# A change to a kernel

A Trainium2 kernel in Tile. Each change is traced through the code before it is run; then its result is given, and at the end why.

## The inputs

From the reference program:

~~~python
D_MODEL = 1024
BATCH = 1
SEQ = 512
DEPTH = 2
GRID_W = 64
CTX_LEN = 256
HEAD_DIM = 64
ROPE_THETA = 10000.0
Q_BLOCK = 128
EPS = 1e-6
B_WIDTH = D_MODEL // 4
B_GROUPS = 4
B_GROUP_DIM = B_WIDTH // B_GROUPS
POOL_WINDOWS = (2, 4, 8, 16)
A_WIDTH = D_MODEL - B_WIDTH
A_Q_HEADS = A_WIDTH // HEAD_DIM
A_KV_HEADS = A_Q_HEADS // 3
A_GROUP = A_Q_HEADS // A_KV_HEADS
A_KV_WIDTH = A_KV_HEADS * HEAD_DIM
A_IN_WIDTH = A_WIDTH + 2 * A_KV_WIDTH + B_WIDTH
D_CH = D_MODEL // 4
C_QK_DIM = HEAD_DIM
C_V_DIM = 2 * HEAD_DIM
C_WIDTH = D_MODEL - D_CH
C_HEADS = C_WIDTH // C_V_DIM
CONV_WIDTH = 31
C_IN_WIDTH = 3 * C_WIDTH + 2 * D_CH
FFN_HIDDEN = -(-8 * D_MODEL // (3 * 256)) * 256
ALPHA = (2.0 * DEPTH) ** 0.25
BETA = (8.0 * DEPTH) ** -0.25
F32 = jnp.float32
RET_HEADS = 4
RET_HEAD_DIM = D_MODEL // 2 // RET_HEADS
RET_VALUE_DIM = D_MODEL // 2 // RET_HEADS
RET_CHUNK = 128
RET_WIDTH = RET_HEADS * RET_VALUE_DIM
WIN_Q_HEADS = 8
WIN_KV_HEADS = 2
WINDOW = 128
N_GROUPS = 4
def setup_inputs(seed=0):
    out = dict(first_inputs(seed))
    for name, value in second_inputs(seed + 1).items():
        if name != "x":
            out[name + "_2"] = value
    return out
def setup_inputs(seed=0):
    import zlib
    import numpy as np
    out = dict(_drawn_inputs(seed))
    spreads = {}
    factors = {'ctx': 2.786,
     'ab_q_gain': 8.0,
     'ab_k_gain': 8.0,
     'ab_pool_scale': 7.62,
     'cd_lambda_q1': 3.876,
     'cd_lambda_k1': 8.0,
     'cd_lambda_q2': 8.0,
     'cd_lambda_k2': 8.0,
     'cd_subln_gain': 6.868,
     'cd_conv_b': 8.0,
     'cd_conv_ln_g': 8.0,
     'cd_conv_ln_b': 25.54,
     'ada_b': 3.278,
     'ret_gn_gain_2': 7.971,
     'sink_logit_2': 21.692,
     'router_coarse_b_2': 20.701,
     'router_fine_b_2': 7.745}
    for name, (base, spread) in spreads.items():
        noise = np.random.default_rng([zlib.crc32(name.encode()), seed]).standard_normal(out[name].shape)
        drawn = base * np.exp(spread * noise) if base else spread * noise
        out[name] = jnp.asarray(drawn.astype(out[name].dtype))
    for name, factor in factors.items():
        out[name] = (out[name] * factor).astype(out[name].dtype)
    return out
~~~

## The kernel

This version passes the check below. Parts that the changes do not touch are left out, as marked.

~~~python
import math
from contextlib import ExitStack
import numpy as np
import concourse.bass as bass
import concourse.tile as tile
from concourse import mybir
from concourse.bass import ds
from concourse._compat import with_exitstack
F32 = mybir.dt.float32
F32R = mybir.dt.float32r
BF16 = mybir.dt.bfloat16
I32 = mybir.dt.int32
# ... lines 13 to 16 left out
P = 128
D = 1024
KB = D // P
N_LAT, N_CTX = 512, 256
# ... lines 21 to 27 left out
N_EXP = 32
# ... lines 29 to 32 left out
def shape_constants():
# ... lines 34 to 42 left out
    row = np.repeat(np.arange(N_LAT // 64, dtype=f), 64)
    col = np.tile(np.arange(64, dtype=f), N_LAT // 64)
    parts = [[], []]
# ... lines 46 to 52 left out
    for d in (128, 64):
        half = d // 2
# ... lines 55 to 61 left out
    for wi, w in enumerate(POOL_WINDOWS):
        for n, t0, tiles in ((N_CTX, 0, 2), (N_LAT, 2, 4)):
# ... lines 64 to 70 left out
            for j in range(tiles):
# ... lines 72 to 80 left out
    d = np.arange(256)
    ang = 2.0 * np.pi * np.outer(d, d) / 256.0
# ... lines 83 to 96 stand in the diff
        if key not in self.pages:
            self.pages[key] = self.K.pg([P, 2, 512] if lat else [P, 4, 256], F32R, "xT")
        return self.pages[key]
    def at(self, part, k, c0, n, nk=1):
        if c0 >= N_CTX:
            v = self.page(part, k, c0)[:, k % 2:k % 2 + nk, c0 - N_CTX:c0 - N_CTX + n]
        else:
            v = self.page(part, k, c0)[:, k % 4:k % 4 + nk, c0:c0 + n]
        return v[:, 0, :] if nk == 1 else v
    @staticmethod
# ... lines 107 to 119 stand in the diff
        return self.per.tile(shape, dt, name=name, tag=name, bufs=1)
    def sm(self, shape, name, dt=F32, bufs=4):
# ... lines 122 to 127 stand in the diff
        return self.ps.tile([P, 1024], F32, name=name, tag="b2", bufs=2)
    def raw(self, src, a, b, eng=None):
        t = self.rawp.tile([P, 2048], F32, name="raw", tag="raw")
        v = t[:, :a * b].rearrange("p (a b) -> p a b", a=a)
        (eng or self.nc.sync).dma_start(v, src)
        return v
    def bc_row(self, row_ap, n, name, scale=None):
# ... lines 135 to 137 left out
        if scale is not None:
# ... lines 139 to 147 left out
    def split(self, src, shape, name="w", lo_eng=None):
        nc = self.nc
        hi, lo = self.pg(shape, F32R, name + "h"), self.pg(shape, F32R, name + "l")
        nc.scalar.activation(hi, src, AF.Copy)
        (lo_eng or nc.vector).tensor_sub(lo, src, hi.bitcast(F32))
        return hi, lo
# ... lines 154 to 158 left out
    def evac_hilo(self, hi, lo, ps, scale=None):
# ... lines 160 to 166 left out
    def put_cat(self, cat, k0, nk, c0, ps, scale=None):
# ... lines 168 to 176 left out
        nc, I = self.nc, self.I
# ... lines 178 to 187 left out
        ps = self.b1()
# ... lines 189 to 194 left out
        nc, I = self.nc, self.I
# ... lines 196 to 208 left out
        ps = self.b1()
# ... lines 210 to 217 left out
    def ada_start(self, l):
# ... lines 219 to 221 left out
        self.mrow[l] = self.tc.dram_tile([2, 6 * D], F32, name=f"mrow{l}")
        return [lambda g=g, k=k: self.ada_step(l, g, k) for g in range(3) for k in range(KB)]
    def ada_step(self, l, g, k):
        nc, I = self.nc, self.I
        if k == 0:
            self.ada_ps = self.b1("ada")
        w = self.raw(I["ada_w"][l, k * P:(k + 1) * P, g * 2048:(g + 1) * 2048].rearrange("p (q f) -> p q f", q=4), 4, 512)
        for q in range(4):
            nc.tensor.matmul(self.ada_ps[32 * q:32 * q + 32, :], self.sT[:, k].rearrange("p c r -> p (c r)"),
# ... lines 231 to 237 stand in the diff
                                bass.AP(tensor=row.tensor, offset=row.offset, ap=[[0, 32], [1, 512]]))
        nc.vector.tensor_add(r, self.ada_ps, r)
# ... lines 240 to 252 left out
    def mod_cols(self, l, which, lc, lnkey, name):
        nc = self.nc
        sh, sc = self.mcol(l, 3 * which, lc), self.mcol(l, 3 * which + 1, lc)
# ... lines 256 to 258 left out
        if lnkey is None:
            nc.vector.tensor_scalar(g3, sc, 1.0, None, op0=ALU.add)
# ... lines 261 to 270 left out
    def ln_stats(self, s, eps_col, n=D):
        nc = self.nc
        k = max(1, n // 512)
        st = self.sm([P, k, 6], "lnst")
        for i in range(k):
            w = min(n, 512)
            nc.vector.bn_stats(st[:, i, :], s[:, i * w:(i + 1) * w])
        mv = self.sm([P, 2], "lnmv")
        nc.vector.bn_aggr(mv, st)
        sd = self.sm([P, 3], "lnsd")
# ... lines 281 to 283 left out
    def ln_z(self, x, eps_col):
# ... lines 285 to 287 left out
        z = self.pg([P, D], F32, "z")
        nc.scalar.activation(z, x, AF.Identity, bias=sd[:, 2:3], scale=sd[:, 1:2])
        return z
    def affine(self, eng, x, z, gbc, bbc):
        eng.tensor_mul(x, z, gbc)
        eng.tensor_add(x, x, bbc)
    def to_xT(self, z, c0, G, B, X):
        nc = self.nc
        for h in range(2):
            ps = self.b1("tr")
# ... lines 298 to 304 stand in the diff
                                     bias=B[:, k:k + 1], scale=G[:, k:k + 1])
                nc.vector.tensor_scalar(hf[:, j, :], ps[:, j * P:(j + 1) * P], G[:, k:k + 1], B[:, k:k + 1],
                                        op0=ALU.mult, op1=ALU.add)
            s = X.span(c0)
            for j in range(0, 4, s):
                k = 4 * h + j
                nc.vector.tensor_sub(X.at(1, k, c0, P, s), hf[:, j:j + s, :], X.at(0, k, c0, P, s).bitcast(F32))
    def wparts(self, w2d, c0, n, pool_lo=0):
        kk, per = 2048 // n, 1024 // n
        parts = []
        for u in range(KB // kk):
            r = self.raw(w2d[u * kk * P:(u + 1) * kk * P, c0:c0 + n].rearrange("(k p) f -> p k f", p=P), kk, n)
            for s in range(kk // per):
                hi, lo = self.split(r[:, s * per:(s + 1) * per, :], [P, per, n])
                parts += [(hi[:, j, :], lo[:, j, :]) for j in range(per)]
        return parts
    def proj_tile(self, parts, X, t0, n, name="pj"):
        ps = self.b1(name)
        for k in range(KB):
            self.mm3(ps[:, :n], X.at(0, k, t0, P), X.at(1, k, t0, P), parts[k][0], parts[k][1], k == 0, k == KB - 1)
        return ps[:, :n]
    def proj(self, w2d, c0, n, X, tiles, sink):
        parts = self.wparts(w2d, c0, n)
        for t in tiles:
            sink(t, self.proj_tile(parts, X, t * P, n))
    def out_proj(self, w2d, cat, tiles, x, gbc, after):
        nc = self.nc
        for o in range(2):
            parts = self.wparts(w2d, o * 512, 512)
            for t in tiles:
                ps = self.proj_tile(parts, cat, t * P, 512)
                xs = x[t][:, o * 512:(o + 1) * 512]
# ... lines 337 to 343 stand in the diff
                    after(t)
    def ffn(self, l, X, tiles, first, x, g2, pre, tail):
        nc, I = self.nc, self.I
        w_in, w_out = I["ffn_w_in"][l], I["ffn_w_out"][l]
        npair = FFN // 256
        has_ctx = tiles[0] < 2
        def hpart(H, j, part, c0, n):
            if c0 >= N_CTX:
                return H[1][j][:, part, c0 - N_CTX:c0 - N_CTX + n]
            return H[0][:, j, part, c0:c0 + n]
        def gemm1(pr):
            ra = self.raw(w_in[:, pr * 256:(pr + 1) * 256].rearrange("(k p) f -> p k f", p=P), 8, 256)
            rg = self.raw(w_in[:, FFN + pr * 256:FFN + (pr + 1) * 256].rearrange("(k p) f -> p k f", p=P), 8, 256)
            H = (self.pg([P, 2, 2, 256], F32R, "hc") if has_ctx else None, [None, None])
            chunks = first if pr == 0 else ([(0, N_CTX)] if has_ctx else []) + [(N_CTX, N_LAT)]
            W = {}
            for c0, n in chunks:
                for j in range(2):
                    if j not in W:
                        W[j] = (self.split(rg[:, :, j * P:(j + 1) * P], [P, KB, P]),
                                self.split(ra[:, :, j * P:(j + 1) * P], [P, KB, P]))
                    if c0 >= N_CTX and H[1][j] is None:
                        H[1][j] = self.pg([P, 2, 512], F32R, "hl")
                    ps = self.b2("ag")
                    for o, (wh, wl) in ((512, W[j][0]), (0, W[j][1])):
# ... lines 369 to 375 stand in the diff
                    nc.scalar.activation(hh, sg[:, :n], AF.Copy)
                    nc.vector.tensor_sub(hpart(H, j, 1, c0, n), sg[:, :n], hh.bitcast(F32))
            return H
        def gemm2(pr, H, tail):
            rw = self.raw(w_out[pr * 256:(pr + 1) * 256, :].rearrange("(j p) f -> p j f", p=P), 2, D)
            wp = [self.split(rw[:, j, :].rearrange("p (a f) -> p a f", a=2), [P, 2, 512]) for j in range(2)]
            if pr == npair - 1:
                pre()
            for t in tiles:
                for o in range(2):
                    ps = self.b1("y")
# ... lines 387 to 393 stand in the diff
                if pr == npair - 1:
                    tail(t)
        prev = None
        for pr in range(npair):
            cur = gemm1(pr)
            if prev is not None:
# ... lines 400 to 413 left out
    def rms_heads(self, x, sq, heads):
        nc = self.nc
        nc.gpsimd.tensor_mul(sq, x, x)
        ss = self.sm([P, heads], "ss")
# ... lines 418 to 424 left out
        ps = self.b1("fl")
# ... lines 426 to 462 left out
    def x_src(self, t):
        I = self.I
        return I["ctx"][0, t * P:(t + 1) * P, :] if t < 2 else I["x"][0, (t - 2) * P:(t - 1) * P, :]
    def start0(self):
        nc, tc = self.nc, self.tc
        steps = self.ada_start(0)
        x0 = [self.pg([P, D], F32, "x0") for t in range(6)]
        for t in range(6):
            nc.scalar.dma_start(x0[t], self.x_src(t))
        lat = [self.pg([P, 2, 512], F32, "xr") for _ in range(4)]
        cx = [self.pg([P, 4, 256], F32, "xr") for _ in range(2)]
# ... lines 474 to 483 left out
                        nc.scalar.activation(lat[2 * h + i][:, :, (t - 2) * P:(t - 1) * P],
                                             ps[:, 256 * i:256 * i + 256].rearrange("p (k f) -> p k f", k=2), AF.Copy)
# ... lines 486 to 492 stand in the diff
            for k in range(KB):
                v = cx[k // 4][:, k % 4, :] if lc else lat[k // 2][:, k % 2, :]
                h = X.at(0, k, c0, n)
                nc.scalar.activation(h, v, AF.Identity, bias=B[:, k:k + 1], scale=G[:, k:k + 1])
                nc.vector.tensor_scalar(v, v, G[:, k:k + 1], B[:, k:k + 1], op0=ALU.mult, op1=ALU.add)
                nc.vector.tensor_sub(X.at(1, k, c0, n), v, h.bitcast(F32))
        return X, steps[8:]
    def layer0(self, X, extra):
        nc, I = self.nc, self.I
        extra = list(extra)
        R = [self.pg([P, 16, 64], F32, "R") for _ in range(6)]
# ... lines 504 to 510 stand in the diff
        tab = self.pg([P, 2, 4, 2, 64], F32, "tab")
        for i, g in enumerate((gq, gk)):
# ... lines 513 to 519 left out
        def norm_rot(t):
# ... lines 521 to 523 left out
            for h0, nh, i, g in ((0, 12, 0, gq), (12, 4, 1, gk)):
# ... lines 525 to 538 left out
            return f
        for o in (0, 1, 2):
# ... lines 541 to 547 stand in the diff
            s = 64 * (g % 2)
            nc.gpsimd.dma_start(wpool[s:s + 64, g // 2, s:s + 64], I["ab_w_pool"][0, g])
        for t0, nt in ((0, 2), (2, 4)):
# ... lines 551 to 555 left out
            for b in range(2):
                ps = self.b1("pool")
                for gi in range(2):
                    w = 2 * b + gi
                    for j in range(nt):
                        lo, hi = max(0, j * P - 8), min(n, j * P + 136)
                        o0 = lo - (j * P - 8)
# ... lines 563 to 569 stand in the diff
                self.evac_hilo(cat.at(0, 6 + b, t0 * P, n), cat.at(1, 6 + b, t0 * P, n), ps[:, :n], scale=self.vs[:, b:b + 1])
        def flip_k(kv):
            kT = []
            ks = [self.pg([P, 6, 2, 64], F32R, "ks") for _ in range(2)]
# ... lines 574 to 577 left out
            for v in range(2):
# ... lines 579 to 581 left out
                kT.append(d)
# ... lines 583 to 595 left out
        for hp in range(6):
            for t in range(6):
# ... lines 598 to 621 left out
                for s in range(s_n):
                    for i in range(2):
                        kv = (2 * hp + i) // 3
                        nc.tensor.matmul(ps[64 * i:64 * i + 64, :P], VU(s, 64 * kv, 64), PT[i][:, s, :],
                                         start=(s == 0), stop=(s == s_n - 1))
                self.evac_hilo(cat.at(0, hp, t * P, P), cat.at(1, hp, t * P, P), ps[:, :P])
        while extra:
            extra.pop(0)()
        return cat
    def ln_cb(self, X, GB, gbc, bbc, eps, save=None):
        def f(t):
            z = self.ln_z(self.x[t], eps)
            self.to_xT(z, t * P, *GB[t], X)
            self.affine(self.nc.gpsimd, self.x[t], z, gbc, bbc)
# ... lines 636 to 638 left out
    def first(self):
        nc, I = self.nc, self.I
        X, steps = self.start0()
        self.vec_columns()
        tiles = range(6)
        lc = [1, 1, 0, 0, 0, 0]
        cat = self.layer0(X, steps + self.ada_start(1))
        x = self.x_load(tiles, self.x_src)
        for t in tiles:
            nc.gpsimd.tensor_scalar(x[t], x[t], ALPHA, None, op0=ALU.mult)
        g1 = [self.bc_row(self.mrow[0][c:c + 1, 2 * D:3 * D], D, "g1") for c in range(2)]
# ... lines 650 to 656 stand in the diff
        g2 = [self.bc_row(self.mrow[0][c:c + 1, 5 * D:6 * D], D, "g2") for c in range(2)]
        GB2 = [self.mod_cols(1, 0, c, ("ln2_g", "ln2_b", 0), f"m2{c}") for c in range(2)]
        st = {}
# ... lines 660 to 666 stand in the diff
            if t >= 2:
                self.affine(nc.gpsimd, x[t], z, st["gb"], st["bb"])
                nc.scalar.dma_start(self.x_saved(t), x[t])
        self.ffn(0, X, tiles, ((0, N_CTX), (N_CTX, N_LAT)), x, [g2[c] for c in lc], pre, tail)
        self.dump_x("x_l0")
        cat = self.layer1(st["X"])
        lat = range(2, 6)
        x = self.x_load(lat, self.x_saved)
        g1 = self.bc_row(self.mrow[1][0:1, 2 * D:3 * D], D, "g1")
# ... lines 676 to 689 stand in the diff
            self.affine(nc.gpsimd, x[t], z, st["gb"], st["bb"])
            nc.scalar.dma_start(self.x_saved(t), x[t])
        self.ffn(1, X, lat, ((N_CTX, 256), (N_CTX + 256, 256)), x, [g2] * 6, pre1, tail1)
        self.dump_x("x_l1")
        return st["X"]
    def layer1(self, X):
        nc, I = self.nc, self.I
# ... lines 697 to 719 left out
        U, zT = self.pg([P, 4, 256], F32, "U"), self.pg([P, 2, 512], F32, "zT")
        def s_u(t, ps):
# ... lines 722 to 727 left out
            nc.scalar.activation(zT[:, :, (t - 2) * P:(t - 1) * P], tp[:, 0:256].rearrange("p (b f) -> p b f", b=2), AF.Copy)
        self.proj(w_in, 1024, 512, X, every, s_k1)
# ... lines 730 to 737 stand in the diff
                    V[t] = self.pg([P, 6, P], F32, "V")
                put(V[t][:, 2 * i:2 * i + 2, :], ps.rearrange("p (h f) -> p h f", f=P))
            self.proj(w_in, 1536 + 256 * i, 256, X, every, s_v)
# ... lines 741 to 747 stand in the diff
                ks = self.pg([P, 6, 2, 64], F32R, "ks")
# ... lines 749 to 754 left out
                kT.append(d)
# ... lines 756 to 764 left out
                qT.append(d)
            return qT, kT
        def rows(h, t, qT, kT):
            pr, nms = [], []
            for i in range(2):
                ps = self.b2("sc")
# ... lines 771 to 774 left out
                pr.append(p)
                nms.append(nm)
            w = self.sm([P, 2], "dw")
# ... lines 778 to 782 left out
            for s in range(6):
# ... lines 784 to 789 stand in the diff
            for t in lat:
# ... lines 791 to 798 stand in the diff
            nc.gpsimd.tensor_mul(sq, ot, ot)
            ss = self.sm([P, 6], "oss")
            nc.vector.reduce_sum(ss, sq, axis=AX.X)
            nc.scalar.activation(ss, ss, AF.Sqrt, bias=self.eps[:, 0:1], scale=1.0 / 128.0)
            rs = self.sm([P, 6], "ors")
            nc.vector.reciprocal(rs, ss)
            nc.vector.tensor_mul(ot, ot, rs.unsqueeze(2).to_broadcast([P, 6, P]))
            for h0, nh in ((0, 4), (4, 2)):
                ps = self.b1("ot")
                for j in range(nh):
                    nc.tensor.transpose(ps[:, j * P:(j + 1) * P], ot[:, h0 + j, :], self.ident)
                self.put_cat(cat, h0, nh, t * P, ps[:, :nh * P].rearrange("p (h f) -> p h f", f=P), scale=sg)
# ... lines 811 to 817 stand in the diff
        e = self.sm([P, 4], "lame", bufs=1)
# ... lines 819 to 821 left out
        nc.scalar.activation(e[:, 0:2], e[:, 0:2], AF.Exp)
# ... lines 823 to 830 stand in the diff
            for b in range(2):
                w = self.vs[:, 9 + 2 * j + b:10 + 2 * j + b]
                src, dst, tm = zT[:, b, lo + j - 15:hi + j - 15], cv[:, b, lo:hi], tmp[:, i % 2, lo:hi]
                eng = nc.vector if b else nc.gpsimd
                if i == 0:
                    eng.tensor_scalar(dst, src, w, self.vs[:, 3 + b:4 + b], op0=ALU.mult, op1=ALU.add)
                elif b:
                    nc.vector.scalar_tensor_tensor(dst, src, w, dst, op0=ALU.mult, op1=ALU.add)
# ... lines 839 to 844 stand in the diff
        for t in range(4):
            ps = self.b1("cvt")
            for b in range(2):
                nc.tensor.transpose(ps[:, b * P:(b + 1) * P], cv[:, b, t * P:(t + 1) * P], self.ident)
            mv, sd = self.ln_stats(ps[:, 0:256], 0, 256)
            nc.vector.tensor_scalar(zn[:, t, :], ps[:, 0:256], mv[:, 0:1], sd[:, 1:2], op0=ALU.subtract, op1=ALU.mult)
        for b in range(2):
# ... lines 852 to 858 stand in the diff
            nc.vector.tensor_sub(cat.at(1, 6 + b, N_CTX, N_LAT), y, h.bitcast(F32))
    def decay(self):
        nc, I = self.nc, self.I
        a = I["ret_decay_logit_2"]
        x = self.sm([P, 8], "dlx", bufs=1)
        nc.gpsimd.dma_start(x, bass.AP(tensor=a.tensor, offset=a.offset, ap=[[0, P], [1, 8]]))
        y, w, u, v = (self.sm([P, 8], f"dl{i}", bufs=1) for i in range(4))
# ... lines 866 to 878 left out
        lg = self.sm([P, 8], "dlg", bufs=1)
# ... lines 880 to 893 left out
    def even(self, X):
        nc, I = self.nc, self.I
# ... lines 896 to 907 left out
        sl = I["sink_logit_2"]
# ... lines 909 to 920 left out
        def s_a(dst, scale):
            def f(t, ps):
# ... lines 923 to 929 left out
                for i, d in enumerate(dst):
# ... lines 931 to 935 left out
        def s_g(t, ps):
# ... lines 937 to 943 stand in the diff
            kT, qT = [], []
            for h in range(2):
# ... lines 946 to 952 left out
                kT.append(d)
            qs = [self.pg([P, 8, 2, 64], F32R, "qs") for _ in range(4)]
# ... lines 955 to 964 left out
        def window(t, qT, kT):
# ... lines 966 to 992 left out
            for pair in range(4):
# ... lines 994 to 1009 left out
                c0 = N_CTX + t * P
# ... lines 1011 to 1014 left out
        for i in range(2):
            parts = self.wparts(w_in, 512 + 256 * i, 256)
# ... lines 1017 to 1028 left out
        for h in range(4):
# ... lines 1030 to 1039 left out
            mv = self.sm([P, 4, 2], "gmv")
            for t in range(4):
                st = self.sm([P, 6], "gst")
                nc.vector.bn_stats(st, ps[:, t * P:(t + 1) * P])
                nc.vector.bn_aggr(mv[:, t, :], st)
            sd = self.sm([P, 2, 4], "gsd")
# ... lines 1046 to 1050 left out
        for t in range(4):
            y = Y[t // 2][:, t % 2]
            nc.vector.tensor_mul(y, y, ga[t // 2][:, t % 2, :].rearrange("p (h d) -> p h d", d=P))
            tp = self.b1("yt")
            for h in range(4):
                nc.tensor.transpose(tp[:, h * P:(h + 1) * P], y[:, h, :], self.ident)
            self.put_cat(cat, 0, 4, N_CTX + t * P, tp.rearrange("p (h d) -> p h d", d=P))
        return cat
    def dft_consts(self):
        I = self.I
        u = self.raw(I["c_dft_s"].rearrange("(k p) f -> p k f", p=P), 4, 512)
        s = [self.split(u[:, 2 * i:2 * i + 2, :], [P, 2, 512]) for i in range(2)]
        u = self.raw(I["c_dft_d"].rearrange("(k p) f -> p k f", p=P), 2, 512)
        return s, self.split(u, [P, 2, 512])
# ... lines 1065 to 1071 stand in the diff
                f0 = (2 * g + b) * P
                ps = self.b1("f1")
                for t in range(4):
                    sh, sl = cs_[t // 2]
                    self.mm3(ps, xs[t][0][:, f0:f0 + P], xs[t][1][:, f0:f0 + P], sh[:, t % 2, :], sl[:, t % 2, :], t == 0, t == 3)
                self.evac_hilo(ah[:, b, :], al[:, b, :], ps)
            for b in range(2):
                k = 2 * g + b
                cs, sn = slice(b * P, (b + 1) * P), slice(256 + b * P, 256 + (b + 1) * P)
                pq = self.b2("f2")
                for j in range(2):
# ... lines 1083 to 1091 stand in the diff
                h = X.at(0, k, N_CTX, N_LAT)
                nc.scalar.activation(h, y, AF.Copy)
                nc.gpsimd.tensor_sub(X.at(1, k, N_CTX, N_LAT), y, h.bitcast(F32))
        return X
    def moe_consts(self):
        nc = self.nc
        def io(name, shape, pattern, base, cm, dt=F32):
            t = self.pt(name, shape, dt)
# ... lines 1100 to 1109 left out
    def mix_out(self, l, w, cat):
        I, x, nc = self.I, self.x, self.nc
        self.xTf = [self.pg([P, 2, 512], F32, "xTf") for _ in range(4)]
        self.xg = self.tc.dram_tile([N_LAT, D], F32, name=f"xg{l}")
        G, B = self.col("ln1_gain_2", l), self.col("ln1_bias_2", l)
        gb = self.bc_row(I["ln1_gain_2"][l:l + 1], D, "lng")
        bb = self.bc_row(I["ln1_bias_2"][l:l + 1], D, "lnb")
        def after(t):
# ... lines 1118 to 1131 left out
            xp = self.pg([P, KB, P], F32, "xp")
            nc.scalar.activation(xp, x[t].rearrange("p (f k) -> p k f", k=KB), AF.Copy)
            nc.scalar.dma_start(self.xg[(t - 2) * P:(t - 1) * P, :], xp.rearrange("p k f -> p (k f)"))
        self.out_proj(w, cat, range(2, 6), x, None, after)
    def route(self, l):
        nc, I = self.nc, self.I
        def tl(shape, name, dt=F32):
            return self.small.tile(shape, dt, name=name, tag=name, bufs=1)
        self.posm = tl([P, 4, 32], "posm")
        self.info = tl([P, 4, 32, 6], "info", BF16)
        self.tabf = tl([P, 8], "tabf")
        self.tabi = tl([1, 2, 8], "tabi", I32)
        wr = self.pg([P, KB, 36], F32, "wr")
        nc.gpsimd.dma_start(wr[:, :, 0:4], I["router_coarse_w_2"][l].rearrange("(k p) e -> p k e", p=P))
        nc.gpsimd.dma_start(wr[:, :, 4:36], I["router_fine_w_2"][l].rearrange("(k p) e -> p k e", p=P))
        br = tl([36, 1], "br")
        nc.gpsimd.dma_start(br[0:4], I["router_coarse_b_2"][l:l + 1].rearrange("o e -> e o"))
        nc.gpsimd.dma_start(br[4:36], I["router_fine_b_2"][l:l + 1].rearrange("o e -> e o"))
        ps = self.b1("lg")
        for k in range(KB):
            nc.tensor.matmul(ps[:36, :], wr[:, k, :], self.xTf[k // 2][:, k % 2, :], start=(k == 0), stop=(k == KB - 1))
        lT = self.pg([36, 512], F32, "lT")
        nc.vector.tensor_scalar(lT, ps[:36, :], br, None, op0=ALU.add)
# ... lines 1155 to 1161 stand in the diff
            return a.unsqueeze(2).to_broadcast([P, 4, n])
        def first_max(oh, src, m, n, w):
# ... lines 1164 to 1166 left out
            v = self.sm([P, 4], "fm")
            nc.vector.reduce_max(v, oh, axis=AX.X)
            nc.vector.tensor_tensor(oh, oh, b4(v, n), op=ALU.is_equal)
        ohg, cm, ec = tl([P, 4, 4], "ohg"), tl([P, 4], "cm"), tl([P, 4, 4], "ec")
# ... lines 1171 to 1185 stand in the diff
        ps = self.b1("cnt")
        for t in range(4):
            for u in range(t + 1):
                nc.tensor.matmul(ps[:, t * 32:(t + 1) * 32], self.trib[:, 0 if u == t else 1, :], Mb[:, u, :],
# ... lines 1190 to 1196 stand in the diff
        cnt = tl([P, 32], "cntb")
        nc.vector.tensor_copy(cnt, ps[:, 128:160])
        nc.vector.tensor_mul(T2, M, self.tm)
        nc.vector.tensor_copy(self.info[:, :, :, 5], T2)
        nc.vector.scalar_tensor_tensor(self.info[:, :, :, 0], oh1, 4.0, T2, op0=ALU.mult, op1=ALU.add)
        nc.vector.tensor_scalar(self.info[:, :, :, 1], M, self.pidx, None, op0=ALU.mult)
        nc.vector.tensor_tensor(ec, C, b4(cm, 4), op=ALU.subtract)
        nc.scalar.activation(ec, ec, AF.Exp)
        pg = tl([P, 4], "pg")
        nc.vector.reduce_sum(pg, ec, axis=AX.X)
        nc.vector.reciprocal(pg, pg)
        g = tl([P, 4, 4], "g")
        nc.vector.tensor_sub(g[:, 0], m2, m1)
# ... lines 1210 to 1214 left out
        nc.vector.tensor_mul(oh0, oh0, b4(g[:, 2], 32))
        nc.vector.tensor_mul(oh1, oh1, b4(g[:, 3], 32))
        nc.vector.tensor_add(oh0, oh0, oh1)
        for i in range(3):
            nc.vector.tensor_copy(self.info[:, :, :, 2 + i], oh0)
            if i < 2:
                nc.vector.tensor_sub(oh0, oh0, self.info[:, :, :, 2 + i])
        return cnt
    def overflow_table(self, cnt):
        nc = self.nc
        def tl(shape, name, dt=F32):
            return self.small.tile(shape, dt, name=name, tag=name, bufs=1)
# ... lines 1227 to 1242 left out
    def slots(self, e, xe, off=None):
        nc = self.nc
        sel = self.sm([P, 4, P], "sele", BF16, bufs=2)
        if off is None:
            pe, inf = self.posm[:, :, e:e + 1], self.info[:, :, e, :]
        else:
            pe = self.sm([P, 4, 1], "pe", bufs=1)
            nc.vector.tensor_scalar(pe, self.posm[:, :, ds(e, 1)], off, None, op0=ALU.subtract)
            inf = self.sm([P, 4, 6], "inf", BF16, bufs=1)
            nc.vector.tensor_copy(inf, self.info[:, :, ds(e, 1), :].rearrange("p t o c -> p t (o c)"))
        for t in range(4):
            nc.vector.tensor_scalar(sel[:, t, :], self.iota_s, pe[:, t, :], None, op0=ALU.is_equal)
        ps = self.b1("inf")
        for t in range(4):
            nc.tensor.matmul(ps[:, 0:6], sel[:, t, :], inf[:, t, :], start=(t == 0), stop=(t == 3))
        iv = self.sm([P, 10], "iv")
        nc.vector.tensor_copy(iv[:, 0:6], ps[:, 0:6])
        nc.vector.scalar_tensor_tensor(iv[:, 6:7], iv[:, 5:6], 128.0, iv[:, 1:2], op0=ALU.mult, op1=ALU.add)
        nc.vector.scalar_tensor_tensor(iv[:, 7:8], iv[:, 0:1], 128.0, iv[:, 1:2], op0=ALU.mult, op1=ALU.add)
        nc.vector.tensor_scalar(iv[:, 8:9], iv[:, 6:7], 0.0, self.pidx, op0=ALU.is_ge, op1=ALU.mult)
        idx = self.sm([P, 2], "idx", I32)
        nc.vector.tensor_scalar(idx, iv[:, 6:8], 4096.0, iv[:, 8:9], op0=ALU.add, op1=ALU.add)
        nc.vector.reduce_sum(iv[:, 9:10], iv[:, 2:5], axis=AX.X)
        nc.gpsimd.indirect_dma_start(out=xe, out_offset=None, in_=self.xg[:, :],
# ... lines 1267 to 1279 stand in the diff
            for j in range(4):
                nc.tensor.transpose(tp[:, j * P:(j + 1) * P], xe[:, (4 * h + j) * P:(4 * h + j + 1) * P], self.ident)
# ... lines 1282 to 1295 stand in the diff
        tp = self.b1("ht")
        for j in range(4):
# ... lines 1298 to 1305 stand in the diff
                for o in range(2):
                    self.mm3(pd[o], hl[:, 0, k, :], hl[:, 1, k, :], wh[:, o, :], wl[:, o, :], k == 0, k == 3)
        y = self.pg([P, D], F32, "y")
        for o in range(2):
            nc.scalar.activation(y[:, o * 512:(o + 1) * 512], pd[o], AF.Identity, scale=gate)
        return nc.gpsimd.indirect_dma_start(out=yb[:, :], out_offset=bass.IndirectOffsetOnAxis(ap=idx[:, 1:2], axis=0),
                                            in_=y, in_offset=None, bounds_check=2 * N_LAT - 1, oob_is_err=False)
    def moe(self, l, done):
        nc, tc = self.nc, self.tc
        x = self.x
        XE = [self.pg([P, D], F32, "XE") for _ in range(3)]
        for b in XE:
            nc.gpsimd.memset(b, 0.0)
# ... lines 1319 to 1332 stand in the diff
                           skip_runtime_bounds_check_because="chunks past the first hold over 128 of 1024 slots each")
        with tc.For_i(0, n) as i:
            ev = nc.values_load(self.tabi[0:1, 0, ds(i, 1)], min_val=0, max_val=31,
# ... lines 1336 to 1342 stand in the diff
        for t in range(4):
            ys[t] = [self.pg([P, D], F32, "ys") for _ in range(2)]
            for k in range(2):
                (nc.sync if k else nc.scalar).dma_start(ys[t][k], yb[k * N_LAT + t * P:k * N_LAT + (t + 1) * P, :])
# ... lines 1347 to 1353 left out
    def second(self, X):
        nc, I = self.nc, self.I
        self.moe_consts()
        cat = self.even(X)
        x = self.x_load(range(2, 6), self.x_saved)
        self.mix_out(0, I["w_out_even_2"][0], cat)
        self.dump_x("x_m0")
        xs = {}
        def done0(t):
            xs[t] = self.split(x[t + 2], [P, D], "fx")
            nc.gpsimd.tensor_scalar(x[t + 2], x[t + 2], ALPHA, None, op0=ALU.mult)
        self.moe(0, done0)
        X = self.fourier(xs, self.dft_consts())
# ... lines 1367 to 1398 left out
~~~

## The check

Each version is built for the chip and then run in the instruction-level simulator with its race detector on. The run must end, and the outputs must be finite and agree with the reference within bounds. A version can fail by a data race, a semaphore race, a deadlock, NaN or inf, wrong values, a read of memory that it has not written, or a refusal by the build. The simulator fills memory that was never written with NaN and refuses most reads of bytes that still belong to an earlier tile. Tile gives a tile its slot at its first write; tiles of one tag take their slots in the order in which the code first writes them, while other ready work may be reordered; a deadlock over slots is found when the kernel is built. The race detector takes semaphore waits and drains, with what follows from them, as order. Queue order serves between TensorE's matmuls and transposes, except in the row-tile case below; on another engine it does not order a compute instruction's write after an earlier compute instruction's read, whatever the distance. It also counts as data races, when nothing orders them, two engines on one PSUM bank and 32-partition quadrant, reads included; two matmuls from different row tiles of one tiling mode into one bank and quadrant; and two Pool instructions in which different Q7 cores both read or both write the same 16 partitions, the cores being counted from each operand's start partition. A wait on an engine's compute instruction covers its earlier compute instructions. Most reads of SBUF or PSUM bytes last written under another tensor's name are refused, padding included.

## Change 1, to the kernel above

~~~diff
--- before.py
+++ after.py
@@ -83,14 +83,8 @@
     c["c_dft_d"] = np.concatenate([np.cos(ang) / 16.0, np.sin(ang) / 16.0], 1).astype(f)
     return c
 class XT:
-    def __init__(self, K, ctx, now=True):
+    def __init__(self, K):
         self.K, self.pages = K, {}
-        for k in range(0, KB, 2) if now else ():
-            for part in range(2):
-                self.page(part, k, N_CTX)
-        for k in range(0, KB, 4) if now and ctx else ():
-            for part in range(2):
-                self.page(part, k, 0)
     def page(self, part, k, c0):
         lat = c0 >= N_CTX
         key = part, lat, k // (2 if lat else 4)
@@ -107,13 +101,14 @@
     def span(c0):
         return 2 if c0 >= N_CTX else 4
 class Kern:
-    PAGES = 38
+    PAGES, HALVES = 37, 5
     def __init__(self, ctx, tc, I, out, dbg):
         self.ctx, self.tc, self.nc, self.I, self.out, self.dbg = ctx, tc, tc.nc, I, out, dbg or {}
         e = ctx.enter_context
         self.per = e(tc.tile_pool(reuse_waits="tile", name="per", bufs=1))
         self.rawp = e(tc.tile_pool(reuse_waits="tile", name="rawp", bufs=4))
         self.small = e(tc.tile_pool(reuse_waits="tile", name="small", bufs=4))
+        self.half = e(tc.tile_pool(reuse_waits="tile", name="half", bufs=self.HALVES))
         self.arena = e(tc.tile_pool(reuse_waits="tile", name="arena", bufs=self.PAGES))
         self.ps = e(tc.tile_pool(reuse_waits="tile", name="ps", bufs=4, space=PSUM))
     def pt(self, name, shape, dt=F32):
@@ -122,6 +117,8 @@
         return self.small.tile(shape, dt, name=name, tag=name, bufs=bufs)
     def pg(self, shape, dt, name):
         return self.arena.tile(shape, dt, name=name, tag="pg")
+    def hp(self, shape, name, dt=F32):
+        return self.half.tile(shape, dt, name=name, tag="hp")
     def b1(self, name="b1"):
         return self.ps.tile([P, 512], F32, name=name, tag="b1", bufs=4)
     def b2(self, name="b2"):
@@ -231,7 +228,7 @@
                              w[:, q, :], start=(k == 0), stop=(k == KB - 1))
         if k < KB - 1:
             return
-        r = self.pg([P, 512], F32, "adar")
+        r = self.hp([P, 512], "adar")
         for q in range(4):
             row = I["ada_b"][l:l + 1, g * 2048 + q * 512:g * 2048 + (q + 1) * 512]
             nc.gpsimd.dma_start(r[32 * q:32 * q + 32, :],
@@ -298,7 +295,7 @@
             for j in range(4):
                 k = 4 * h + j
                 nc.tensor.transpose(ps[:, j * P:(j + 1) * P], z[:, k * P:(k + 1) * P], self.ident)
-            hf = self.pg([P, 4, P], F32, "hf")
+            hf = self.hp([P, 4, P], "hf")
             for j in range(4):
                 k = 4 * h + j
                 nc.scalar.activation(X.at(0, k, c0, P), ps[:, j * P:(j + 1) * P], AF.Identity,
@@ -337,7 +334,7 @@
                 if gbc is None:
                     nc.vector.tensor_add(xs, xs, ps)
                 else:
-                    yt = self.pg([P, 512], F32, "ot")
+                    yt = self.hp([P, 512], "ot")
                     nc.vector.tensor_mul(yt, ps, gbc[t][:, o * 512:(o + 1) * 512])
                     nc.gpsimd.tensor_add(xs, xs, yt)
                 if o == 1:
@@ -369,7 +366,7 @@
                         for k in range(KB):
                             self.mm3(ps[:, o:o + n], wh[:, k, :], wl[:, k, :], X.at(0, k, c0, n), X.at(1, k, c0, n),
                                      k == 0, k == KB - 1)
-                    sg = self.pg([P, 512], F32, "sg")
+                    sg = self.hp([P, 512], "sg")
                     nc.scalar.activation(sg[:, :n], ps[:, 512:512 + n], AF.Silu)
                     nc.vector.tensor_mul(sg[:, :n], sg[:, :n], ps[:, 0:n])
                     hh = hpart(H, j, 0, c0, n)
@@ -387,7 +384,7 @@
                     for j in range(2):
                         self.mm3(ps, hpart(H, j, 0, t * P, P), hpart(H, j, 1, t * P, P), wp[j][0][:, o, :], wp[j][1][:, o, :],
                                  j == 0, j == 1)
-                    yt = self.pg([P, 512], F32, "yt")
+                    yt = self.hp([P, 512], "yt")
                     nc.vector.tensor_mul(yt, ps, g2[t][:, o * 512:(o + 1) * 512])
                     xs = x[t][:, o * 512:(o + 1) * 512]
                     nc.gpsimd.tensor_add(xs, xs, yt)
@@ -486,7 +483,7 @@
         for s in steps[:8]:
             s()
         GB = [self.mod_cols(0, 0, lc, None, f"m0{lc}") for lc in range(2)]
-        X = XT(self, True)
+        X = XT(self)
         for lc in (1, 0):
             G, B = GB[lc]
             c0, n = (0, 256) if lc else (256, 512)
@@ -504,7 +501,7 @@
         vu = [self.pg([P, 2, 512], F32, "vu") for _ in range(3)]
         rope = self.pg([P, 4, 128], F32, "rope")
         nc.gpsimd.dma_start(rope, I["c_rope"][:, :, 0:128])
-        gq, gk = self.sm([P, 64], "gq", bufs=1), self.sm([P, 64], "gk", bufs=1)
+        gq, gk = self.hp([P, 64], "gq"), self.hp([P, 64], "gk")
         for g, nm in ((gq, "ab_q_gain"), (gk, "ab_k_gain")):
             a = I[nm]
             nc.gpsimd.dma_start(g, bass.AP(tensor=a.tensor, offset=a.offset, ap=[[0, P], [1, 64]]))
@@ -541,7 +538,7 @@
             self.proj(I["ab_w_in"][0], o * 512, 512, X, range(6), sink(o))
         def VU(t, c0, n):
             return vu[t // 2][:, t % 2, c0:c0 + n]
-        cat = XT(self, True)
+        cat = XT(self)
         wpool = self.pg([P, 2, P], F32, "wpool")
         nc.gpsimd.memset(wpool, 0.0)
         for g in range(4):
@@ -563,7 +560,7 @@
                         nc.tensor.matmul(ps[64 * gi:64 * gi + 64, lo:hi], VU(t0 + j, 256 + 64 * w, 64),
                                          band[t0 + j][:, w, o0:o0 + hi - lo], start=(j == 0), stop=(j == nt - 1),
                                          skip_group_check=True)
-                pl = self.pg([P, 512], F32, "pl")
+                pl = self.hp([P, 512], "pl")
                 nc.scalar.activation(pl[:, :n], ps[:, :n], AF.Copy)
                 ps = self.b1("mix")
                 nc.tensor.matmul(ps[:, :n], wpool[:, b, :], pl[:, :n], start=True, stop=True)
@@ -650,7 +647,7 @@
         gb = self.bc_row(I["ln1_g"][0:1], D, "lng", ALPHA)
         bb = self.bc_row(I["ln1_b"][0:1], D, "lnb", ALPHA)
         GB = [self.mod_cols(0, 1, c, ("ln1_g", "ln1_b", 0), f"m1{c}") for c in range(2)]
-        X = XT(self, True)
+        X = XT(self)
         self.out_proj(I["ab_w_out"][0], cat, tiles, x, [g1[c] for c in lc],
                       self.ln_cb(X, [GB[c] for c in lc], gb, bb, 0))
         self.dump_x("x_ln1")
@@ -660,7 +657,7 @@
         def pre():
             st["gb"] = self.bc_row(I["ln2_g"][0:1], D, "lng", ALPHA)
             st["bb"] = self.bc_row(I["ln2_b"][0:1], D, "lnb", ALPHA)
-            st["X"] = XT(self, True)
+            st["X"] = XT(self)
         def tail(t):
             z = self.ln_z(x[t], 0)
             self.to_xT(z, t * P, *GB2[lc[t]], st["X"])
@@ -676,14 +673,14 @@
         gb = self.bc_row(I["ln1_g"][1:2], D, "lng", ALPHA)
         bb = self.bc_row(I["ln1_b"][1:2], D, "lnb", ALPHA)
         GB = self.mod_cols(1, 1, 0, ("ln1_g", "ln1_b", 1), "m3")
-        X = XT(self, False)
+        X = XT(self)
         self.out_proj(I["cd_w_out"][0], cat, lat, x, [g1] * 6, self.ln_cb(X, [GB] * 6, gb, bb, 0))
         self.dump_x("x_ln1b")
         g2 = self.bc_row(self.mrow[1][0:1, 5 * D:6 * D], D, "g2")
         def pre1():
             st["gb"] = self.bc_row(I["ln2_g"][1:2], D, "lng", ALPHA)
             st["bb"] = self.bc_row(I["ln2_b"][1:2], D, "lnb", ALPHA)
-            st["X"] = XT(self, False)
+            st["X"] = XT(self)
         def tail1(t):
             z = self.ln_z(x[t], 0)
             self.to_xT(z, t * P, self.col("ln2_g", 1), self.col("ln2_b", 1), st["X"])
@@ -730,8 +727,6 @@
         self.proj(w_in, 512, 512, X, every, s_qk)
         self.proj(w_in, 0, 512, X, lat, s_q)
         self.proj(w_in, 2304, 512, X, lat, s_u)
-        cv = self.pg([P, 2, 512], F32, "cv")
-        self.conv(zT, cv)
         for i in range(3):
             def s_v(t, ps):
                 if t not in V:
@@ -741,7 +736,7 @@
         lam = self.lam()
         sg = self.sm([P, 1], "sgain", bufs=1)
         nc.vector.tensor_scalar(sg, self.vs[:, 2:3], 1.0 - LAM_INIT, None, op0=ALU.mult)
-        cat = XT(self, False)
+        cat = XT(self)
         def flip_head(h):
             qT, kT = [], []
             for i in range(2):
@@ -784,6 +779,7 @@
                 nc.tensor.matmul(ps[:, :P], PT[:, s, :], V[s][:, h, :], start=(s == 0), stop=(s == 5))
             nc.scalar.activation(RQ[t][:, 2 * h:2 * h + 2, :].rearrange("p i d -> p (i d)"), ps[:, :P], AF.Identity,
                                  scale=nms[0][:, 3:4])
+        taps = self.conv(zT)
         cur = flip_head(0)
         for h in range(6):
             qT, kT = cur
@@ -791,8 +787,10 @@
                 if t == 3 and h < 5:
                     cur = flip_head(h + 1)
                 rows(h, t, qT, kT)
-            if h == 3:
-                self.conv_out(cv, cat)
+                for _ in range(2):
+                    cv = next(taps, None)
+                    if cv is not None:
+                        self.conv_out(cv, cat)
         for t in lat:
             ot = RQ[t].rearrange("p (h i) d -> p h (i d)", i=2)
             sq = self.pg([P, 6, P], F32, "osq")
@@ -811,7 +809,7 @@
         return cat
     def lam(self):
         nc, I = self.nc, self.I
-        v = self.pg([P, 4, 64], F32, "lamv")
+        v = self.hp([P, 4, 64], "lamv")
         for i, n in enumerate(("cd_lambda_q1", "cd_lambda_k1", "cd_lambda_q2", "cd_lambda_k2")):
             a = I[n]
             nc.gpsimd.dma_start(v[:, i, :], bass.AP(tensor=a.tensor, offset=a.offset, ap=[[0, P], [1, 64]]))
@@ -823,8 +821,9 @@
         nc.vector.tensor_sub(e[:, 2:3], e[:, 1:2], e[:, 0:1])
         nc.vector.tensor_scalar(e[:, 3:4], e[:, 2:3], -LAM_INIT, None, op0=ALU.add)
         return e[:, 3:4]
-    def conv(self, zT, cv):
-        nc = self.nc
+    def conv(self, zT):
+        nc = self.nc
+        cv = self.pg([P, 2, 512], F32, "cv")
         tmp = self.pg([P, 2, 512], F32, "cvt")
         for i, j in enumerate([15] + [j for j in range(31) if j != 15]):
             lo, hi = max(0, 15 - j), min(512, 527 - j)
@@ -839,6 +838,7 @@
                 else:
                     nc.gpsimd.tensor_scalar(tm, src, w, None, op0=ALU.mult)
                     nc.gpsimd.tensor_add(dst, dst, tm)
+            yield cv if i == 30 else None
     def conv_out(self, cv, cat):
         nc = self.nc
         zn = self.pg([P, 4, 256], F32, "zn")
@@ -852,7 +852,7 @@
             ps = self.b1("cvt")
             for t in range(4):
                 nc.tensor.transpose(ps[:, t * P:(t + 1) * P], zn[:, t, b * P:(b + 1) * P], self.ident)
-            y = self.pg([P, 512], F32, "cvy")
+            y = self.hp([P, 512], "cvy")
             nc.scalar.activation(y, ps, AF.Silu, bias=self.vs[:, 7 + b:8 + b], scale=self.vs[:, 5 + b:6 + b])
             h = cat.at(0, 6 + b, N_CTX, N_LAT)
             nc.scalar.activation(h, y, AF.Copy)
@@ -937,7 +937,7 @@
             g = ga[(t - 2) // 2][:, t % 2, :]
             nc.scalar.activation(g, ps, AF.Silu)
             nc.gpsimd.tensor_mul(g, g, gng)
-        cat = XT(self, False, False)
+        cat = XT(self)
         self.proj(w_in, 2048, 512, X, lat, s_qb)
         self.proj(w_in, 2560, 256, X, lat, s_kv)
         def win_flip():
@@ -1065,7 +1065,7 @@
     def fourier(self, xs, consts):
         nc = self.nc
         cs_, (dh, dl) = consts
-        X = XT(self, False)
+        X = XT(self)
         for g in range(4):
             ah, al = self.pg([P, 2, 512], F32R, "ah"), self.pg([P, 2, 512], F32R, "al")
             for b in range(2):
@@ -1083,9 +1083,9 @@
                     self.mm3(pq[:, 0:258], dh[:, j, cs], dl[:, j, cs], ah[:, j, 0:258], al[:, j, 0:258], j == 0, j == 1)
                 for j in range(2):
                     self.mm3(pq[:, 512:768], dh[:, j, sn], dl[:, j, sn], ah[:, j, 256:512], al[:, j, 256:512], j == 0, j == 1)
-                q = self.pg([P, 256], F32, "fq")
+                q = self.hp([P, 256], "fq")
                 nc.scalar.activation(q, pq[:, 512:768], AF.Copy)
-                y = self.pg([P, 512], F32, "fy")
+                y = self.hp([P, 512], "fy")
                 nc.vector.tensor_copy(y[:, 0:257:256], pq[:, 0:257:256])
                 nc.vector.tensor_sub(y[:, 1:256], pq[:, 1:256], q[:, 1:256])
                 nc.vector.tensor_add(y[:, 511:256:-1], pq[:, 1:256], q[:, 1:256])
@@ -1155,7 +1155,10 @@
         ps = self.b1("lgt")
         for t in range(4):
             nc.tensor.transpose(ps[:, t * 36:(t + 1) * 36], lT[:, t * P:(t + 1) * P], self.ident[:36, :36])
-        L = tl([P, 4, 36], "L")
+        scr = self.pg([P, 7, 144], F32, "scr")
+        def sc(i, n):
+            return scr[:, i, :4 * n].rearrange("p (t e) -> p t e", t=4)
+        L, FM, oh0, oh1, M, T2 = (sc(i, 36 if i == 0 else 32) for i in range(6))
         nc.vector.tensor_copy(L, ps[:, :144].rearrange("p (t e) -> p t e", t=4))
         C, F = L[:, :, 0:4], L[:, :, 4:36]
         def b4(a, n):
@@ -1171,15 +1174,13 @@
         first_max(ohg, C, cm, 4, self.wt[:, 0:4])
         pen = tl([P, 4, 4], "pen")
         nc.vector.tensor_scalar(pen, ohg, -1.0, 1.0e30, op0=ALU.add, op1=ALU.mult)
-        FM = tl([P, 4, 32], "FM")
         F4, M4 = F.rearrange("p t (g e) -> p t g e", g=4), FM.rearrange("p t (g e) -> p t g e", g=4)
         nc.vector.tensor_tensor(M4, F4, ohg.unsqueeze(3).to_broadcast([P, 4, 4, 8]), op=ALU.mult)
         nc.vector.tensor_tensor(M4, M4, pen.unsqueeze(3).to_broadcast([P, 4, 4, 8]), op=ALU.add)
-        oh0, oh1, m1, m2 = tl([P, 4, 32], "oh0"), tl([P, 4, 32], "oh1"), tl([P, 4], "m1"), tl([P, 4], "m2")
+        m1, m2 = tl([P, 4], "m1"), tl([P, 4], "m2")
         first_max(oh0, FM, m1, 32, self.wt)
         nc.vector.scalar_tensor_tensor(FM, oh0, -3.0e30, FM, op0=ALU.mult, op1=ALU.add)
         first_max(oh1, FM, m2, 32, self.wt)
-        M = tl([P, 4, 32], "M")
         nc.vector.tensor_add(M, oh0, oh1)
         Mb = tl([P, 4, 32], "Mb", BF16)
         nc.vector.tensor_copy(Mb, M)
@@ -1190,7 +1191,6 @@
                                  start=(u == 0), stop=(u == t))
         for t in range(4):
             nc.tensor.matmul(ps[:, 128:160], self.trib[:, 1, :], Mb[:, t, :], start=(t == 0), stop=(t == 3))
-        T2 = tl([P, 4, 32], "T2")
         nc.vector.scalar_tensor_tensor(T2.rearrange("p t e -> p (t e)"), ps[:, 0:128], 1.0, M.rearrange("p t e -> p (t e)"),
                                        op0=ALU.add, op1=ALU.mult)
         nc.vector.tensor_scalar(self.posm, T2, -1.0, None, op0=ALU.add)
@@ -1267,13 +1267,13 @@
                                      in_offset=bass.IndirectOffsetOnAxis(ap=idx[:, 0:1], axis=0),
                                      bounds_check=N_LAT - 1, oob_is_err=False)
         return xe, idx, iv[:, 9:10]
-    def expert(self, l, yb, e, slot):
-        nc, I = self.nc, self.I
-        xe, idx, gate = slot
+    def units(self, name, l, e, k):
         es = slice(e, e + 1) if isinstance(e, int) else ds(e, 1)
-        def units(name, k):
-            w = I[name][l, es].rearrange("o (p k) f -> p (o k) f", p=P)
-            return [self.raw(w[:, u * k // 2:(u + 1) * k // 2, :], k // 2, 4096 // k) for u in range(2)]
+        w = self.I[name][l, es].rearrange("o (p k) f -> p (o k) f", p=P)
+        return [self.raw(w[:, u * k // 2:(u + 1) * k // 2, :], k // 2, 4096 // k) for u in range(2)]
+    def expert_up(self, l, e, slot):
+        nc = self.nc
+        xe = slot[0]
         xh, xl = self.pg([P, KB, P], F32R, "xeh"), self.pg([P, KB, P], F32R, "xel")
         for h in range(2):
             tp = self.b1("xt")
@@ -1282,14 +1282,14 @@
             self.evac_hilo(xh[:, 4 * h:4 * h + 4, :], xl[:, 4 * h:4 * h + 4, :], tp.rearrange("p (k s) -> p k s", k=4))
         pgu = self.b2("gu")
         for o, name in ((0, "expert_w_gate_2"), (512, "expert_w_up_2")):
-            for u, r in enumerate(units(name, 8)):
+            for u, r in enumerate(self.units(name, l, e, 8)):
                 for s in range(2):
                     wh, wl = self.split(r[:, 2 * s:2 * s + 2, :], [P, 2, 512], lo_eng=nc.gpsimd if s == 1 and u == 0 else None)
                     for j in range(2):
                         k = 4 * u + 2 * s + j
                         self.mm3(pgu[:, o:o + 512], xh[:, k, :], xl[:, k, :], wh[:, j, :], wl[:, j, :], k == 0, k == KB - 1)
-        h = self.pg([P, 4, P], F32, "h")
-        sg = self.pg([P, 512], F32, "sg")
+        h = self.hp([P, 4, P], "h")
+        sg = self.hp([P, 512], "sg")
         nc.scalar.activation(sg, pgu[:, 0:512], AF.Silu)
         nc.vector.tensor_mul(h.rearrange("p k f -> p f k"), sg.rearrange("p (f k) -> p f k", k=4),
                              pgu[:, 512:1024].rearrange("p (f k) -> p f k", k=4))
@@ -1298,8 +1298,12 @@
             nc.tensor.transpose(tp[:, j * P:(j + 1) * P], h[:, j, :], self.ident)
         hl = self.pg([P, 2, 4, P], F32R, "htl")
         self.evac_hilo(hl[:, 0], hl[:, 1], tp.rearrange("p (j s) -> p j s", j=4))
+        return hl
+    def expert_down(self, l, yb, e, slot, hl):
+        nc = self.nc
+        xe, idx, gate = slot
         pd = [self.b1("dn"), self.b1("dn")]
-        for u, r in enumerate(units("expert_w_down_2", 4)):
+        for u, r in enumerate(self.units("expert_w_down_2", l, e, 4)):
             for j in range(2):
                 wh, wl = self.split(r[:, j, :].rearrange("p (a f) -> p a f", a=2), [P, 2, 512])
                 k = 2 * u + j
@@ -1319,14 +1323,17 @@
         cnt = self.route(l)
         yb = tc.dram_tile([2 * N_LAT, D], F32, name=f"yb{l}")
         sl = [self.slots(e, XE[e % 3]) for e in range(2)]
-        sc = []
-        for e in range(N_EXP):
+        sc, hid = [], {}
+        for e in range(N_EXP + 1):
             if e + 2 < N_EXP:
                 sl.append(self.slots(e + 2, XE[(e + 2) % 3]))
-            s = self.expert(l, yb, e, sl[e])
-            for o in sc:
-                tc.declare_no_dep(s.ins, o.ins, reason="each slot has a row of its own")
-            sc.append(s)
+            if e < N_EXP:
+                hid[e] = self.expert_up(l, e, sl[e])
+            if e > 0:
+                s = self.expert_down(l, yb, e - 1, sl[e - 1], hid.pop(e - 1))
+                for o in sc:
+                    tc.declare_no_dep(s.ins, o.ins, reason="each slot has a row of its own")
+                sc.append(s)
             if e == 2:
                 self.overflow_table(cnt)
         n = nc.values_load(self.tabi[0:1, 1, 0:1], min_val=0, max_val=7,
@@ -1336,7 +1343,8 @@
                                 skip_runtime_bounds_check_because="an entry of the list of valid chunks")
             off = self.sm([P, 1], "off", bufs=1)
             nc.vector.tensor_copy(off, self.tabf[:, ds(i, 1)])
-            self.expert(l, yb, ev, self.slots(ev, XE[0], off))
+            slot = self.slots(ev, XE[0], off)
+            self.expert_down(l, yb, ev, slot, self.expert_up(l, ev, slot))
         gb = self.bc_row(self.I["ln2_gain_2"][l:l + 1], D, "lng")
         bb = self.bc_row(self.I["ln2_bias_2"][l:l + 1], D, "lnb")
         ys = {}
~~~

### Trace

1. The hunks in order.
 - `XT.__init__` loses its eager `page` calls; every `XT(...)` call follows.
 - `PAGES` goes from 38 to 37, and pool `half` (tag "hp", 5 bufs) is new.
 - `adar`, `hf`, `ot`, `sg`, `yt`, `gq`, `gk`, `pl`, `lamv`, `cvy`, `fq`, `fy`, `h` move to `hp`.
 - `conv` becomes a generator that allocates `cv`, driven from the head loop; `conv_out` follows its last tap.
 - `route` puts `L, FM, oh0, oh1, M, T2` in one page `scr`.
 - `expert` splits into `expert_up` and `expert_down`, the latter one expert behind.

2. XT. Does dropping the early `page` calls reorder slots? A slot comes at first write, and `page` in `at` makes the same tile on demand with the same key `part, lat, k // (2 if lat else 4)`. The first writes stand where they stood. The early calls wrote nothing, so no slot order changes.

3. Sizes in `hp`. The largest tiles are [P,512] and [P,4,P] fp32, 2048 bytes; `lamv` is 1024, `fq` 1024, `gq` 256. The pool takes 5 × 2048 = 10240 bytes. Arena gives back 4096. `small` gives back 576 for `L`, 5 × 512 for the other five, and 512 for `gq` and `gk`: 3648. Net growth is 2496 bytes. Arena 151552, raw 32768 and half 10240 make 194560; the Trainium skill's SBUF page gives about 208 KiB usable, so about 18,300 remain for `per` and `small`. Their members are partly in left-out lines, so the total cannot be formed.

4. Can five `hp` slots deadlock? `gq` and `gk` are the only long holders, through the `norm_rot` work. Beside them an `adar` (one per eighth step) and then `pl` need one at a time; three slots are left. In `ffn`, `sg` is written, multiplied and split; `yt` is written by VectorE and read by Pool. Neither waits on a later `hp` tile. In the expert, `sg` is written first and `h` second; `h` ends at its transposes. In `fourier`, `fq` and `fy` make two. No chain needs six.

5. Who writes `hp` bytes before a read? `adar`: four DMAs cover partitions 0-127, 512 columns, then the add. `hf`: `tensor_scalar` fills all four j before the subtraction. `sg[:, :n]` is written and read with the same n, 256 or 512. `pl[:, :n]` likewise. `fy` gets columns 0 and 256, then 1-255, then 511 down to 257: all 512. `fq` is written whole. All closed.

6. The generator. `taps = self.conv(zT)` runs nothing until the first `next`. Trip h=0, t=2 runs taps i=0 and i=1. Tap 0 has j=15, so lo=0 and hi=512: both halves of `cv` are filled from `zT` before any accumulation. Tap i=1 (j=0) has lo=15, hi=512, source columns 0 to 497: in bounds. Two taps a trip put i=30 on the 16th trip, h=3, t=5, as its first `next`; `yield cv` then calls `conv_out` once. The second `next` ends the generator and gives None, as do the remaining 8 trips. `cat` k=6,7 is therefore written once, before `return cat`.

7. Is the tap traffic ordered against the heads? Half b=0 is Pool throughout, with `tm` in SBUF; b=1 is VectorE. The Pool ops read and write the same partitions, so each Q7 core handles its own 16, and Tile's dependencies cover `cv` and `tmp`. `conv_out` reads both halves of `cv` through TensorE transposes, a tracked dependence. All operands are SBUF, legal for Pool.

8. Does holding `zT`, `cv`, `cvt` through the heads starve 37 pages? Visible shapes suggest RQ 4, the K rows 6, V 6: 16; the three conv pages make 19. Two sets of `qT`, `kT` (4 each) make 27, `ks`/`qs` about 2, probabilities and PT about 3: about 32. At `conv_out` the h=3 set has finished its reads, and `zn` plus two `cat` pages are added: below 32. Some of these allocations sit in left-out lines. X is dead by then, and `cv` no longer stands beside it during the V projections, where the old peak was: X 12, RQ and K rows 10, V 6, weights 4, a few singles.

9. Arena elsewhere with 37. In `ffn`, X 12, x 6, g2 2, current and previous H 6, W 8 make 34, with `sg` now outside. The last `gemm2` with the new X: x 6, g2 2, H 3, wp 4, gain and bias 2, X 12, z 1 make 30. `fourier`: fx 8, dft 6, x 4, X 8, ah/al 2 up to 4: 30. `layer0` projections: X 12, R 6, vu 3, rope, tab, weights 8 make 31 plus temporaries. These fit; `even` is partly left out.

10. `scr`. 7 × 144 × 4 = 4032 bytes, within the 4096-byte page. The generator yields rows 0-5 for six names. `FM` uses columns 0:128 of row 1; splitting into (t e) and `T2.rearrange("p t e -> p (t e)")` merge back contiguously. `L` is filled by the copy from PSUM, `FM` by the `mult` through `M4`, `oh0` and `oh1` in `first_max`, whose first lines are left out but unchanged; `M` by the add, `T2` by `scalar_tensor_tensor`. Row 6 is never read. Later readers run inside `route`; `cnt`, which it returns, is a `tl` tile.

11. Delayed `expert_down`: do `iv` and `idx` run out? Both have 4 bufs. In trip e, `slots(e+2)` is called while e-1's `gate` and `idx` await `expert_down(e-1)`. Live sets are e-1, e, e+1, e+2: exactly 4. In trip 1 they are 0, 1, 2, 3. The set e-2 ended in trip e-1, ahead of this allocation. Trip 32 adds none and drains expert 31.

12. Is XE overwritten early? `slots(e+2)` writes `XE[(e+2) % 3]`, the buffer of expert e-1, whose only reads are transposes in `expert_up(e-1)`, one trip back; `expert_down` unpacks `xe` without reading it. Tile orders the gather behind those reads.

13. PSUM and raw. `pgu` holds one of two two-bank slots and is read out before `expert_down`. `pd` takes two of four `b1` slots; "inf", "xt", "ht" are short and none is first written between `pd`'s start and end. `hl` is a 4096-byte page, two live at most. Raw tiles keep gate, up, down order over four bufs, and each group's splits need only its own two. Gate scaling and scatter still follow the last matmul.

14. Scatter. `declare_no_dep` is applied to each pair as before, each slot has its own row, and the dynamic loop calls up then down within one trip, with `ev` loaded there. `hid.pop(e - 1)` finds its key each time. The reads of `yb` still follow every scatter.

15. No fault is found. The riskiest new access is the fourth `iv`/`idx` set, closed by `bufs=4` and by `expert_down(e - 1)` standing in trip e, before `slots(e + 3)`. Remaining risk lies in the 2496-byte growth and in arena peaks in unseen lines. The forecast is a pass.

Verdict before the run: it passes the check (chance of passing: 80 in 100).

### Result

The version deadlocked.

~~~text
DeadlockException: Deadlock detected!
Tile br_24686 (needed by I-24687, InstDMACopy from kernel.py::1148) is waiting for a slot of tag 'br' (without tag= or offset=, a tile's tag is its name) of pool 'small' (bufs=1); all of that tag's slots are held by br_17442.
Tile raw_4857 (needed by I-4858, InstDMACopy from kernel.py::129) is waiting for a slot of tag 'raw' (without tag= or offset=, a tile's tag is its name) of pool 'rawp' (bufs=4); all of that tag's slots are held by raw_4379, raw_4381, raw_4618, raw_4620.
Tile z_4179 (needed by I-4180, InstActivation from kernel.py::286) is waiting for a slot of tag 'pg' of pool 'arena' (bufs=37); all of that tag's slots are held by g1_3683, lnb_3690, lng_3687, wh_3897, wh_3901, wh_3907, wh_3911, wl_3898, wl_3902, wl_3908, wl_3912, x0_3665, x1_3666, x2_3667, x3_3668, x4_3669, x5_3670, xT_1057, xT_1058, xT_1350, xT_1351, xT_2319, xT_2320, xT_3154, xT_3155, xT_3960, xT_3969, xT_3977, xT_3986, xT_4106, xT_4111, xT_4116, xT_4118, xT_4126, xT_4131, xT_4136, xT_4138.
If the tiles on a line above must be live at the same time, raise bufs= for their tag or give some of them another tag.
  line 1404, in kernel: with tile.TileContext(nc) as tc:
~~~

## Trying a fix

The first `out_proj` in `first` runs out of arena pages, a peak the trace left out. At o=1, after the context tiles, the 37 holders are `x0`-`x5` (6), `wh`/`wl` (8), `g1`, `lng`, `lnb` (3) and 20 `xT`: 8 latent pages of `cat`, 12 of the new X. `z_4179` is the 38th. Weights and `cat` end only with later projections, whose `b1` tiles are first written after this tile's "tr" tiles, which need z. `PAGES` 38 had covered this; `hf` could take z's slot once z was read. The change of `PAGES` to 37 set it off; the `raw` and `br` waits likely follow. Needed: one page fewer here. `ln_cb` can normalise into `x[t]`, which `affine` overwrites anyway. A 38th page would add 4096 bytes to an unknown total.

~~~diff
--- before.py
+++ after.py
@@ -279,9 +279,9 @@
         nc.vector.reciprocal(sd[:, 1:2], sd[:, 0:1])
         return mv, sd
-    def ln_z(self, x, eps_col):
+    def ln_z(self, x, eps_col, out=None):
         nc = self.nc
         mv, sd = self.ln_stats(x, eps_col)
         nc.vector.tensor_scalar(sd[:, 2:3], mv[:, 0:1], sd[:, 1:2], -1.0, op0=ALU.mult, op1=ALU.mult)
-        z = self.pg([P, D], F32, "z")
+        z = self.pg([P, D], F32, "z") if out is None else out
         nc.scalar.activation(z, x, AF.Identity, bias=sd[:, 2:3], scale=sd[:, 1:2])
         return z
@@ -628,5 +628,5 @@
     def ln_cb(self, X, GB, gbc, bbc, eps, save=None):
         def f(t):
-            z = self.ln_z(self.x[t], eps)
+            z = self.ln_z(self.x[t], eps, self.x[t])
             self.to_xT(z, t * P, *GB[t], X)
             self.affine(self.nc.gpsimd, self.x[t], z, gbc, bbc)
~~~

Without z the listed 37 pages suffice, and `ot` and `hf` come from `hp`. The arithmetic is unchanged: the activation is elementwise in place, the transposes read `x[t]`, and `affine` then multiplies it in place, all ordered by Tile. The left-out lines of `ln_cb` likely only save x. No space is added. The arena is exactly full here, and unseen lines of `layer1` and `even` may hide another peak, which is the main risk. Chance of passing: 77 in 100.

The patched version passed the check.

The pass confirms that `first` needed one arena page fewer with 37 pages; the patched version was not run on a chip. The hunks work as one and cure the fault for the check, with `PAGES` still 37. Given up is an overlap: the first `tensor_mul` of `affine` now writes what the transposes read, so it waits for them. That the left-out lines of `ln_cb` only save x was a guess. No other printed place needs mending.

## Why change 1 failed

The deciding rules are the check's: a tile takes its slot at its first write, and tiles of one tag are first written in code order, here in both the arena and the "b1" tag. Before the change the 38th page protected these lines: both "tr" tiles and `affine` could finish with `z` before `hf`, then also an arena tile, took its page.

On a chip. The build stops while the instructions are being ordered, so no program exists and nothing reaches a chip.

The trace in hindsight. Step 9 went wrong. It counted `ffn`, `fourier` and the `layer0` projections against 37, closed with "These fit", and never visited the `out_proj` of `first`, the one place where `cat`, a new X, all six x tiles, two-part weights and the norm rows live together. The bodies of `x_load` and `bc_row` are left out, so the printed code alone does not show where their tiles lie; the message does. Moving `hf` and `ot` to `hp` did not lower this peak: `hf` and `z` need not overlap, and a tile's `ot` is finished before its `z` is written. The patched version lowers it by taking `z` itself out of the arena in `ln_cb`.

Step 2 is right that the removed eager `page` calls took no slot. Step 8's "about 32" rests partly on shapes guessed from what is visible, so it proved nothing either way. Step 15 forecasts a pass and places the remaining arena risk in unseen lines, though the loop of `out_proj` that deadlocked is largely printed and was not counted. The byte sums of step 3 and the `iv` and XE counts of steps 11 and 12 hold on recount.

To carry over. When a change lowers a shared tag's slot count and moves short-lived tiles elsewhere, count the live tiles of that tag at every phase, here above all where an old and a new XT stand together, and check whether the moved tiles were live at the peak at all.
